# A change to a kernel

A Trainium2 kernel in raw Bass. Each change is traced through the code before it is run; then its result is given, and at the end why.

## The inputs

From the reference program:

~~~python
D_MODEL = 1024
BATCH = 1
SEQ = 1024
DEPTH = 2
DEC_BATCH = 1
DEC_SEQ = 64
PAST_LEN = 1024
CHUNK = 64
Q_BLOCK = 128
FOX_HEADS = 8
FOX_HD = 64
FOX_W = FOX_HEADS * FOX_HD
FOX_SCALE = FOX_HD ** -0.5
SWA_HEADS = 8
SWA_KV_HEADS = 2
SWA_GROUP = SWA_HEADS // SWA_KV_HEADS
SWA_HD = 64
SWA_W = SWA_HEADS * SWA_HD
SWA_KV_W = SWA_KV_HEADS * SWA_HD
SWA_SCALE = SWA_HD ** -0.5
SWA_WINDOW = 128
SWA_BACK_CHUNKS = SWA_WINDOW // CHUNK
SWA_KEEP = SWA_WINDOW
MIX_W = FOX_W + SWA_W
IN_SPLITS = (FOX_W, 2 * FOX_W, 3 * FOX_W, 3 * FOX_W + FOX_HEADS, 3 * FOX_W + FOX_HEADS + SWA_W, 3 * FOX_W + FOX_HEADS + SWA_W + SWA_KV_W)
IN_COLS = 3 * FOX_W + FOX_HEADS + SWA_W + 2 * SWA_KV_W
N_MEM = 256
MEM_HEADS = 4
MEM_HD = 128
MEM_W = MEM_HEADS * MEM_HD
MEM_SCALE = MEM_HD ** -0.5
D_FF = 2816
CONV_W = 3
ROPE_THETA = 10000.0
EPS = 1e-6
NEG = -1e30
kernel_name = 'hymba_fox_swa_sink_convglu_stream_step'
~~~

The reference program's inputs, by name, type and shape:

~~~text
x_prompt: float32 [1, 1024, 1024]
x_sample: float32 [1, 64, 1024]
mem_prompt: float32 [1, 256, 1024]
cache_fox_k: float32 [2, 1, 1024, 8, 64]
cache_fox_v: float32 [2, 1, 1024, 8, 64]
cache_fox_logf: float32 [2, 1, 1024, 8]
cache_swa_k: float32 [2, 1, 128, 2, 64]
cache_swa_v: float32 [2, 1, 128, 2, 64]
cache_mem_k: float32 [2, 1, 256, 4, 128]
cache_mem_v: float32 [2, 1, 256, 4, 128]
state_conv: float32 [2, 1, 2, 2816]
ln_mix: float32 [2, 1024]
w_in: float32 [2, 1024, 2312]
b_f: float32 [2, 8]
swa_sinks: float32 [2, 8]
w_out: float32 [2, 1024, 1024]
ln_mem: float32 [2, 1024]
ln_memtok: float32 [2, 1024]
w_mq: float32 [2, 1024, 512]
w_mk: float32 [2, 1024, 512]
w_mv: float32 [2, 1024, 512]
w_mo: float32 [2, 512, 1024]
ln_ffn: float32 [2, 1024]
w_up: float32 [2, 1024, 5632]
w_conv: float32 [2, 3, 2816]
b_conv: float32 [2, 2816]
w_down: float32 [2, 2816, 1024]
ln_final: float32 [1024]
~~~

## The kernel

This version passes the check below. Parts that the changes do not touch are left out, as marked.

~~~python
from contextlib import ExitStack, contextmanager
import numpy as np
import concourse.bass as bass
from concourse import mybir
F32 = mybir.dt.float32
F32R = mybir.dt.float32r
ACT = mybir.ActivationFunctionType
ALU = mybir.AluOpType
ds = bass.ds
DEPTH, D, SEQ, DEC, PAST = 2, 1024, 1024, 64, 1024
T = SEQ + DEC
KT = D // 128
FOX_H, HD = 8, 64
SWA_H, SWA_KV = 8, 2
PAIRS = FOX_H // 2
MEM, MEM_H = 256, 4
# ... lines 17 to 19 left out
KEEP = 128
EPS = 1e-6
NEG = -1e30
# ... lines 23 to 45 left out
    def at(self, kind, more=0, scale=1):
        value = self.n[kind] * scale + more
        for turn, per in self.loops:
            if per[kind]:
                value = turn * (per[kind] * scale) + value
        return value
# ... lines 52 to 65 left out
    def add(self, kind, k=1):
# ... lines 67 to 74 left out
    before = dict(place.n)
# ... lines 76 to 78 left out
    place.n = dict(before)
# ... lines 80 to 83 left out
    place.n = {k: before[k] + turns * per[k] for k in before}
# ... lines 85 to 89 left out
    for _, v in held:
# ... lines 91 to 93 left out
    where, at = {}, [0]
# ... lines 95 to 164 left out
FIRST_OF = {key: n for n, (key, _) in reversed(list(enumerate(HALVES)))}
def encoder_step(nc, xT, memT, slabs, layer_c, final_c, clogf, swa_tail_k, swa_tail_v,
                 o_y, o_fk, o_fv, o_lf, o_sk, o_sv, o_mk, o_mv, o_cv, o_tk, o_tv):
    ctx = ExitStack()
    with ctx:
        def sem(name):
            return ctx.enter_context(nc.semaphore(name))
        at = [(nc.sbuf_base + 31) // 32 * 32]
        def here(name, shape, dt, offset):
            return nc.alloc_sbuf_tensor_at(name, shape, dt, offset=offset)
        def sb(name, shape, dt=F32):
            size = 4 * int(np.prod(shape[1:]))
            offset = at[0]
            at[0] = offset + (size + 31) // 32 * 32
            return here(name, shape, dt, offset)
        XT = sb("XT", [128, KT, T])
        HH0 = at[0]
        HH, HL = (sb(n, [128, KT, T], F32R) for n in ("HH", "HL"))
# ... lines 183 to 194 stand in the diff
        one = sb("one", [128, 1])
        LCS = sb("LCS", [128, DEPTH, N_LC])
        R = sb("R", [128, T])
        FC = sb("FC", [128, KT])
        NSK = sb("NSK", [128, SWA_H + PAIRS])
        RM = sb("RM", [128, MEM])
        CO = sb("CO", [128, FT * 4])
# ... lines 202 to 209 stand in the diff
        KH0, VH0 = at[0], at[0] + 2 * 4 * T
        KH, KL = (sb(n, [128, T], F32R) for n in ("KH", "KL"))
        VH, VL = (sb(n, [128, 9 * 128], F32R) for n in ("VH", "VL"))
        T32 = sb("T32", [128, T])
        XR0 = at[0]
        XR = sb("XR", [128, 3, T])
        PR0 = at[0]
        PR = sb("PR", [128, 3, T])
        PT0 = at[0]
        PTH, PTL = (sb(n, [128, 3, 512], F32R) for n in ("PTH", "PTL"))
        assert at[0] <= nc.sbuf_top, (at[0], nc.sbuf_top)
        MSH, MSL = G0H[:, 1, 0:MEM], G0L[:, 1, 0:MEM]
        ACC = here("ACC", [128, T], F32, PT0)
        SQ = [here(f"SQ{i}", [128, T], F32, o) for i, o in enumerate((PR0, PR0 + 4 * T, PR0 + 8 * T, PT0 + 4 * T, XR0 + 8 * T))]
        SQS = len(SQ)
        SQ_MO = [here(f"SQM{i}", [128, T], F32, o)[:] for i, o in enumerate((KH0, KH0 + 4 * T, VH0, VH0 + 4 * 1152))] + [SQ[4][:]]
        SQ = [t[:] for t in SQ]
        SH, SL = QH, QL
        MSQ = [here(f"MSQ{i}", [128, MEM], F32, PT0 + 4 * MEM * i) for i in range(KT)]
        MACC = MSQ[0]
# ... lines 230 to 235 stand in the diff
        CLF = here("CLF", [8, PAST], F32, VH0 + 4 * 1152)
# ... lines 237 to 243 stand in the diff
        G_ROWS = [(G0H[:, r, :], G0L[:, r, :]) for r in range(2)]
        MR = here("MR", [128, KT, MEM], F32, XR0)
# ... lines 246 to 255 stand in the diff
        GP = here("GP", [128, 2, T + 4], F32, U0 + 16 * T)
        YY = here("YY", [128, 2, T + 4], F32, U0 + 16 * T + 8 * (T + 4))
        assert U0 + 16 * T + 16 * (T + 4) <= PR0
        YT = here("YT", [128, KT, T], F32, HH0)
        GH, GL = [G0H, G1H], [G0L, G1L]
        MEM_ROWS = [G_ROWS[0], G_ROWS[1], (GXH[:], GXL[:]), (QH[:], QL[:])]
# ... lines 262 to 270 left out
        c_ident = nc.inline_tensor(np.eye(128, dtype=np.float32), name="c_ident").ap()
        c_causal = nc.inline_tensor(np.where(k[:, :128] > q, NEG, 0).astype(np.float32), name="c_causal").ap()
        c_tail = nc.inline_tensor(np.where(k[:, :DEC] > q % DEC, NEG, 0).astype(np.float32), name="c_tail").ap()
        seen = np.where(q < 64, k < 192, k >= 64)
        c_band = nc.inline_tensor(np.where(seen, 0, NEG).astype(np.float32), name="c_band").ap()
        x_in = [sem(f"x_in{i}") for i in range(KT)]
        ident_in, const_in, mem_in, const_ok, memset_ok = (sem(n) for n in ("ident_in", "const_in", "mem_in", "const_ok", "memset_ok"))
# ... lines 278 to 288 left out
        p_used = sem("p_used")
# ... lines 290 to 297 left out
        bias_in, trig_in, swap_in, roped = sem("bias_in"), sem("trig_in"), [sem("swap_in0"), sem("swap_in1")], sem("roped")
# ... lines 299 to 311 left out
        def over_tile(place, op, last_reader=False):
            s = place.bank_set()
            for src, a, b in parts(s):
                ins = op(src, a, b)
                if last_reader:
                    ins.then_inc(third_free if a == 768 else free[s], 1)
            return ins
        def probs(st, k, a, b):
            return PR[:, k, a:b] if st["kind"] in ("fox", "fox_s") else PW[:, k, a:b]
# ... lines 321 to 377 left out
        def fox_steps(pair):
# ... lines 379 to 381 left out
            for h in range(2):
                order += [(1 - h if k % 2 else h, b) for k, b in enumerate(blocks)]
            for h, b in order:
# ... lines 385 to 394 left out
                steps.append(dict(kind="fox", h=h, blocks=b, width=sum(widths), heads=len(b),
                                  pieces=[("set", 512 * k, starts[k], n, XR[:, h, 0:n], big, None)
                                          for k, n in enumerate(widths)],
                                  groups=[tiles[a:a + 4] for a in range(0, len(tiles), 4)], plan=plan,
                                  outs=[(64 * h, 64, 0, 64 * h, b[0] * 128, 128 * len(b))], scale=FOX_SCALE))
            tiles = [(j * 128, 128) for j in range(PAST // 128)]
            steps.insert(0, dict(kind="fox_s", pair=pair, width=PAST + DEC, heads=1,
                              pieces=[("set", 0, 0, PAST, XR[:, 2, 0:PAST], big, None),
                                      ("group", 0, PAST, DEC, XR[:, 2, PAST:T], NM1, None)],
                              groups=[tiles[0:4], tiles[4:8], [(PAST, DEC)]],
                              outs=[(64 * h, 64, 64 * h, 64 * h, SEQ, DEC) for h in range(2)], scale=FOX_SCALE))
            return with_rows(steps, G_ROWS[pair % 2])
        def swa_steps():
            rows = WINDOW_ROWS + G_ROWS
            return [st for pair in range(PAIRS) for st in with_rows(pair_steps(pair), rows[pair])]
        def pair_steps(pair):
            steps = []
            kv = 64 * (pair // 2)
# ... lines 413 to 427 stand in the diff
            return [st for head in range(MEM_H) for st in with_rows(head_steps(head), MEM_ROWS[head])]
        def head_steps(head):
            steps = [dict(kind="mem", i=i, head=head, width=2 * MEM, heads=2,
                          pieces=[("set", 512 * h, MEM * h, MEM, zero[:].to_broadcast([128, MEM]), big, None) for h in range(2)],
                          groups=[[(MEM * h + 128 * j, 128) for j in range(MEM // 128) for h in range(2)]],
                          plan=both(MEM // 128, head * 2),
                          outs=[(0, 128, 0, 0, i * 256, 256)], scale=MEM_SCALE) for i in range(NB // 2)]
            steps.insert(0, dict(kind="mem_s", head=head, width=MEM, heads=1,
                              pieces=[("set", 0, 0, MEM, zero[:].to_broadcast([128, MEM]), big, None)],
# ... lines 437 to 442 stand in the diff
            whole = [j for j, (_, rows) in enumerate(tiles) if rows == 128]
            areas = [(128, 0, 128 * len(whole))] if whole else []
            return areas + [(rows, 128 * j, 128) for j, (_, rows) in enumerate(tiles) if rows < 128]
# ... lines 446 to 452 stand in the diff
            load(0)
            load(1)
            for kt in range(KT):
# ... lines 456 to 462 stand in the diff
                sp.wait_ge(w_ready, n - 3)
                load(n)
            for l in range(DEPTH):
                sp.dma_start(o_tk[l], swa_tail_k[l]).then_inc(out_done, 16)
                sp.dma_start(o_tv[l], swa_tail_v[l]).then_inc(out_done, 16)
            sp.wait_ge(out_done, 16 * (2 * DEPTH + KT))
            sp.wait_ge(lf_out, 16 * DEPTH)
            sp.wait_ge(k32_out, 16 * DEPTH)
            sp.wait_ge(t32_out, 16 + 16 * DEPTH * (2 * PAIRS + 3))
            sp.wait_ge(co_out, 16 + 16 * DEPTH)
        @block.gpsimd
        def _(pool):
            pool.memset(zero[:], 0.0).then_inc(memset_ok, 1)
# ... lines 476 to 478 left out
            def split(n):
# ... lines 480 to 483 left out
                pool.tensor_tensor(WH[:, s, :], RAW[:, s, :], zero[:, 0:1].to_broadcast([128, HALF]), ALU.add).then_inc(w_hi, 1)
# ... lines 485 to 490 left out
        def _(pe0):
            place = Place()
            pe0.wait_ge(const_ok, 3)
            pe0.sem_inc(p_used, 3)
# ... lines 495 to 498 left out
            def mm(pe, *a, **k):
                ins = pe.matmul(*a, **k)
                state["last"], state["bare"] = ins, not owed
                if owed:
                    ins.then_inc(owed.pop(0), 1)
# ... lines 504 to 514 left out
            def at(s, c):
                return THIRD if c == 2 else s * 1024 + c * 512
# ... lines 517 to 672 left out
            def stat(pe):
                pe.wait_ge(stat_ready, place.at("norm", 1))
                pe.wait_ge(g_free, place.at("group", 2))
                pe.wait_ge(o_free, place.at("step", 1))
# ... lines 677 to 687 left out
            def value_tiles(pe, src, tiles_of, rows_of, filled):
                pe.wait_ge(*filled)
                for tiles in tiles_of:
                    wait_apart(pe, const_ok, 5, [(g_free, place.at("group", 1))])
                    b = 6 + place.n["group"] % 2
                    for j, tile in enumerate(tiles):
                        rows = rows_of(tile)
# ... lines 695 to 701 left out
            def scores(pe, st):
# ... lines 703 to 722 left out
                elif st["kind"] == "swa":
# ... lines 724 to 726 left out
                    pe.wait_ge(keys_ready, place.at("layer", 2, 2))
# ... lines 728 to 732 left out
                elif st["kind"] == "swa_s":
                    slot = slab(pe, ("win", st["pair"]))
                    st["slot"] = slot
                    product(o, KEEP, QSH[:], QSL[:], WH[:, slot, 0:KEEP], WL[:, slot, 0:KEEP])
                    kv = st["pair"] // 2
                    pe.wait_ge(keys_ready, place.at("layer", 1, 2))
                    product(o + KEEP, DEC, QSH[:], QSL[:], KSH[:, kv, :], KSL[:, kv, :])
                elif st["kind"] == "mem":
# ... lines 741 to 751 left out
                if st["kind"] == "fox_s":
# ... lines 753 to 756 left out
                    product(b, DEC, QSH[:], QSL[:], KH[:, SEQ:T], KL[:, SEQ:T], tail_mask_r)
                    signal(g_full, now=True)
                    place.add("group")
            def transposes(pe, st, s):
                pe.wait_ge(p_ready, place.at("step", s + 1))
                for tiles in st["groups"]:
                    wait_apart(pe, const_ok, 5, [(g_free, place.at("group", 1))])
# ... lines 764 to 770 stand in the diff
                signal(p_used)
            def values(pe, st, s, ring):
                o = OUTS
                pe.wait_ge(o_free, place.at("step", s + 1))
                tile = 0
                n_tiles = sum(len(g) for g in st["groups"])
                for gi, tiles in enumerate(st["groups"]):
# ... lines 778 to 780 left out
                    if st["kind"] == "fox_s" and gi < 2:
                        held_slot = slab(pe, ("cv", st["pair"]))
                    for j, (col, rows) in enumerate(tiles):
                        out, n, q0, first, last = o, 128, 0, tile == 0, tile == n_tiles - 1
                        if "plan" in st:
                            if st["plan"][tile] is None:
# ... lines 787 to 791 left out
                        elif st["kind"] == "fox_s" and rows < 128:
                            v = [x[0:rows, tile * 128:(tile + 1) * 128] for x in (VH, VL)]
                        elif st["kind"] == "fox_s":
                            v = [x[:, held_slot, j * 128:(j + 1) * 128] for x in (WH, WL)]
                        elif st["kind"] == "swa_s":
                            if tile == 0:
                                v = [x[:, st["slot"], KEEP:2 * KEEP] for x in (WH, WL)]
                            else:
                                v = [x[0:rows, 8 * 128:9 * 128] for x in (VH, VL)]
                        else:
                            c = MEM + tile * 128
                            v = [x[:, st["slot"], c:c + 128] for x in (WH, WL)]
                            n, q0 = DEC, 64
                        p = [x[0:rows, slot, j * 128 + q0:j * 128 + q0 + n] for x in (PTH, PTL)]
# ... lines 806 to 839 left out
            def layer(pe, l):
# ... lines 841 to 845 left out
                for pair in range(PAIRS):
# ... lines 847 to 853 left out
                    if pair == 1:
                        pe.wait_ge(o_free, place.at("step", 1))
# ... lines 856 to 860 left out
                pe.wait_ge(o_free, place.at("step", 1))
# ... lines 862 to 864 left out
                pe.wait_ge(o_free, place.at("step", 1))
# ... lines 866 to 870 left out
                pe.wait_ge(o_free, place.at("step", 1))
                down(pe, MEM_ROWS[2:], [("mo", 1, 0), ("mo", 1, 1)])
                def up(pe, f, fresh=None):
                    for r in range(2):
                        project(pe, ("gate", f + r), HH, HL, CH, fresh if r == 0 else None)
                        if r == 0 and fresh is not None:
# ... lines 877 to 893 left out
                place.add("layer")
            for l in range(DEPTH):
                layer(pe0, l)
            stat(pe0)
        def wait_all_read(eng, place):
            eng.wait_ge(free[0], place.uses_of(0, 1))
            eng.wait_ge(free[1], place.uses_of(1, 1))
        def wait_read(eng, place):
# ... lines 902 to 911 stand in the diff
            act0.sem_inc(t32_out, 16)
            act0.sem_inc(co_out, 16)
            def copy(act, out, in_):
                return act.activation(out, in_, ACT.Copy)
            def wait_own(act, ins):
                ins.then_inc(act_self, 1)
                place.add("self")
                act.wait_ge(act_self, place.at("self"))
            def hi(act, pieces):
                for out, in_ in pieces:
                    ins = copy(act, out, in_)
                ins.then_inc(hi_done, 1)
# ... lines 924 to 932 left out
            def group_hi(act, tiles_areas, out):
                act.wait_ge(g_full, place.at("group", 1))
                b = (6 + place.n["group"] % 2) * 512
                hi(act, [(out[0:rows, c:c + n], PS[0:rows, b + c:b + c + n]) for rows, c, n in tiles_areas])
                place.add("group")
            def value_groups(act, groups, rows_of, first=0):
                for tiles in groups:
                    areas = group_areas([(0, rows_of(t)) for t in tiles])
                    group_hi(act, areas, VH[:, (first + tiles[0]) * 128:])
            def residual(act, m, gains, squares):
                if gains is not None:
                    act.activation(HH[:, m, :], XT[:, m, :], ACT.Copy, scale=gains[:, m:m + 1]).then_inc(hi_done, 1)
# ... lines 945 to 951 left out
            def inverse_rms(act):
# ... lines 953 to 955 left out
                wait_own(act, act.activation(R[:, 768:T], PS[:, STAT[2]:STAT[2] + T - 768], ACT.Ln, bias=eps[:]))
                act.activation(R[:], R[:], ACT.Exp, scale=-0.5).then_inc(rms_ready, 1)
# ... lines 958 to 966 left out
            def memory_rms(act):
                s = place.bank_set()
                wait_full(act, place)
                wait_own(act, act.activation(RM[:], PS[:, s * 1024:s * 1024 + MEM], ACT.Ln, bias=eps[:]))
                act.activation(RM[:], RM[:], ACT.Exp, scale=-0.5).then_inc(free[s], 1)
                place.add("use")
            def memory_tile(act, kt):
                if kt == 0:
                    act.wait_ge(mem_in, place.at("layer", 32, 16))
                act.activation(MH[:, kt, :], MR[:, kt, :], ACT.Copy, scale=LC[0][:, C_TOK + kt:C_TOK + kt + 1]).then_inc(hi_done, 1)
            def attention(act, steps, fill, before, hooks):
# ... lines 978 to 984 left out
                for s in range(n + 3):
# ... lines 986 to 988 left out
                    if 2 <= s < n + 2:
                        for tiles in steps[s - 2]["groups"]:
# ... lines 991 to 995 left out
                    if s < n:
                        st = steps[s]
                        wait_read(act, place)
                        place.add("use")
                        if st["kind"] == "fox_s":
# ... lines 1001 to 1010 stand in the diff
                        ins.then_inc(e_ready, 1)
                    if s >= 3:
                        act.wait_ge(o_full, place.at("step", s - 2))
                        hi(act, [(steps[s - 3]["rows"][0][g:g + k, t:t + m], PS[p:p + k, OUTS + c:OUTS + c + m])
# ... lines 1015 to 1020 left out
                place.add("step", n)
                ring[0] = 0
            ring = [0]
            def down(act, gains=None, last=False, squares=SQ):
                for m in range(KT):
                    if gains is not None or last:
# ... lines 1027 to 1030 left out
                if gains is not None or last:
                    split_sums(act)
            def rope_swap(act, base, k):
                for g in range(4):
                    p, w = 32 * g, 32 * (g ^ 1)
                    act.dma_start((RX, RXB)[k][p:p + 32, :], base[w:w + 32, :]).then_inc(swap_in[k], 16)
# ... lines 1037 to 1043 left out
            def layer(act, l):
# ... lines 1045 to 1049 left out
                wait_own(act, act.activation(FZ[:], FZ[:], ACT.Identity, bias=LC[0][0:8, C_BF:C_BF + 1]))
                wait_own(act, act.activation(FA[:], FZ[:], ACT.Abs))
                wait_own(act, act.activation(FA[:], FA[:], ACT.Exp, scale=-1.0))
                act.activation(FA[:], FA[:], ACT.Ln, bias=one[0:8, :]).then_inc(ln_done, 1)
                if l == 0:
                    memory_squares(act)
                act.wait_ge(lf_ready, place.at("layer", 1))
                act.dma_start(o_lf[l], FL[:]).then_inc(lf_out, 16)
                act.wait_ge(c_ready, place.at("layer", 1))
                act.dma_start(decays, C8[:]).then_inc(c_stored, 16)
                def biases(pair):
                    wait_all_read(act, place)
                    act.wait_ge(c_stored, place.at("layer", 16, 16))
                    act.wait_ge(lf_out, place.at("layer", 16, 16))
                    for h in range(2):
                        row = decays[pair * 2 + h:pair * 2 + h + 1, :]
                        act.dma_start(XR[:, h, 0:SEQ], row[:, 0:SEQ].to_broadcast([128, SEQ])).then_inc(bias_in, 16)
                        act.dma_start(XR[64 * h:64 * h + 64, 2, :], row[:, SEQ:N_C8].to_broadcast([64, T])).then_inc(bias_in, 16)
# ... lines 1068 to 1071 left out
                def trig():
                    wait_all_read(act, place)
                    act.dma_start(XR[:, 0, :], cos_t).then_inc(trig_in, 16)
                    act.dma_start(XR[:, 1, :], sin_t).then_inc(trig_in, 16)
# ... lines 1076 to 1083 left out
                for pair in range(PAIRS):
                    def own_values():
                        value_groups(act, V_GROUPS, lambda t: 128 if t < NB else DEC)
# ... lines 1087 to 1098 left out
                        hooks |= {n - 1: lambda: biases(pair + 1), n: lambda: keys(pair + 1, parts_filled)}
                        before[n + 2] = next_queries
                    else:
                        hooks[n - 1] = trig
                    attention(act, fox_steps(pair), fox_fill(pair), before, hooks)
# ... lines 1104 to 1109 stand in the diff
                act.dma_start(o_sk[l], XR[:, 2, SEQ - KEEP:T]).then_inc(k32_out, 16)
                hi(act, [(KH[:], XR[:, 2, :])])
                act.wait_ge(roped, place.at("rope", 2))
                hi(act, [(QH[:], QLS)])
                filled(act)
# ... lines 1115 to 1117 left out
                act.wait_ge(low_keys, place.at("layer", 1))
                for own, src in ((KSH, KH), (KSL, KL)):
                    for h in range(2):
                        for kv in range(2):
                            ins = copy(act, own[64 * h:64 * h + 64, kv, :], src[64 * kv:64 * kv + 64, SEQ:T])
                ins.then_inc(keys_ready, 1)
                filled(act)
                store_t32(act, o_sv[l], SEQ - KEEP, T)
# ... lines 1126 to 1131 left out
                for out, src in ((XKH, KH), (XKL, KL)):
                    for h in range(2):
                        ins = copy(act, out[64 * h:64 * h + 64], src[64 - 64 * h:128 - 64 * h, :])
                ins.then_inc(keys_ready, 1)
                def memory_tokens():
                    act.wait_ge(k32_out, place.at("layer", 16, 16))
# ... lines 1138 to 1141 left out
                hooks = {-1: lambda: value_groups(act, V_GROUPS, lambda t: 128 if t < NB else DEC),
# ... lines 1143 to 1165 left out
                act.wait_ge(co_out, place.at("layer", 16, 16))
# ... lines 1167 to 1194 left out
                place.add("layer")
            for l in range(DEPTH):
                layer(act0, l)
# ... lines 1198 to 1202 left out
        def _(dve0):
            place = Place()
            dve0.sem_inc(free[0], 1)
            dve0.sem_inc(free[1], 1)
            dve0.sem_inc(third_free, 1)
            dve0.sem_inc(g_free, 2)
            dve0.sem_inc(o_free, 1)
# ... lines 1210 to 1223 stand in the diff
                ins.then_inc(dve_self, 1)
                place.add("self")
                dve.wait_ge(dve_self, place.at("self"))
            def lo(dve, pieces):
                dve.wait_ge(hi_done, place.at("hi", 1))
                place.add("hi")
                for out, in_, high in pieces:
                    ins = dve.tensor_tensor(out, in_, high.bitcast(F32), ALU.subtract)
                return ins
            def fill(dve, out, stored=True):
# ... lines 1234 to 1236 left out
                over_tile(place, lambda src, a, b: dve.tensor_tensor(like(out, a, b), src, like(R, a, b), ALU.mult),
                          last_reader=True)
                place.add("use")
            def part_out(dve, part):
                dve.wait_ge(part_full, place.at("part", 1))
                place.add("part")
                if part[0] == "tile":
                    _, _, c, out = part
# ... lines 1245 to 1247 left out
                    dve.tensor_tensor({"T32": T32[:], "QL": QLS}[out][:, a:b], PS[:, THIRD:THIRD + b - a], R[:, a:b], ALU.mult)\
                        .then_inc(third_free, 1)
                elif part[0] == "down":
                    _, _, m, c, _ = part
                    a, b = CH[c]
                    dve.tensor_tensor(XT[:, m, a:b], PS[:, THIRD:THIRD + b - a], XT[:, m, a:b], ALU.add).then_inc(third_free, 1)
                else:
                    _, kind, m = part
                    if kind == "mk":
                        dve.wait_ge(t32_out, place.at("store", 16, 16))
                    out = T32 if kind == "mk" else RX
# ... lines 1259 to 1270 left out
            def sample_queries(dve, high=QH, low=QL):
                wait_all_read(dve, place)
                for out, src in ((QSH, high), (QSL, low)):
                    for h in range(2):
                        r = slice(64 * h, 64 * h + 64)
                        ins = dve.tensor_copy(out[r, r], src[r, SEQ:T].bitcast(F32))
                ins.then_inc(attn_ready, 1)
                place.add("attn")
            def residual_lo(dve, m, gains):
                dve.wait_ge(hi_done, place.at("hi", 1))
                place.add("hi")
                dve.scalar_tensor_tensor(HL[:, m, :], XT[:, m, :], gains[:, m:m + 1], HH[:, m, :].bitcast(F32),
                                         ALU.mult, ALU.subtract).then_inc(h_ready, 1)
# ... lines 1284 to 1301 left out
            def memory_lo(dve, kt):
                dve.wait_ge(hi_done, place.at("hi", 1))
                place.add("hi")
                dve.scalar_tensor_tensor(ML[:, kt, :], MR[:, kt, :], LC[0][:, C_TOK + kt:C_TOK + kt + 1],
                                         MH[:, kt, :].bitcast(F32), ALU.mult, ALU.subtract).then_inc(h_ready, 1)
            def attention(dve, steps, fill, before, hooks):
                n = len(steps)
                def parts_out(s, gap):
                    for part in ended(fill, s, gap):
                        part_out(dve, part)
                def norm(j):
# ... lines 1313 to 1324 stand in the diff
                if -1 in hooks:
                    hooks[-1]()
                for s in range(n + 3):
                    if s < n:
                        st = steps[s]
                        o = place.bank_set() * 1024
                        waits = [(full[place.bank_set()], place.set_count(1))]
                        if s == 0 and st["kind"] == "fox_s":
                            place.add("bias")
                            waits.append((bias_in, place.at("bias", 0, 64)))
# ... lines 1335 to 1340 stand in the diff
                                src, sig = PS[:, o + c:o + c + m], free[place.bank_set()]
                            else:
                                g = (6 + place.n["group"] % 2) * 512
                                wait_apart(dve, memset_ok, 4, [(g_full, place.at("group", 1)),
# ... lines 1345 to 1347 left out
                            half_max = st["kind"] == "fox_s" and j == 0
                            acc = NM1[:] if half_max else NM[:, s % 3, heads:heads + 1]
                            ins = dve.tensor_tensor_reduce(probs(st, s % 3, p, p + m), src, bias, -st["scale"], start[:],
                                                           ALU.add, ALU.min, acc)
                            heads += not half_max
                            if half_max or j == len(st["pieces"]) - 1:
                                ins.then_inc(sig, 1)
# ... lines 1355 to 1361 left out
                    if 2 <= s < n + 2:
                        for tiles in steps[s - 2]["groups"]:
# ... lines 1364 to 1367 left out
                    if s >= 3:
                        high, low = steps[s - 3]["rows"]
# ... lines 1370 to 1374 left out
                place.add("step", n)
                ring[0] = 0
            ring = [0]
            def down(dve, gains=None, last=False, squares=SQ, between={}):
                for m in range(KT):
# ... lines 1380 to 1383 left out
                    if gains is not None and m >= 1:
# ... lines 1385 to 1391 left out
                if gains is not None:
                    residual_lo(dve, KT - 1, gains)
                    add_squares(dve, 3, KT - 1, squares)
                if last:
                    add_squares(dve, KT - 1, KT - 1)
                if gains is not None or last:
# ... lines 1398 to 1404 stand in the diff
                dve.tensor_tensor(out, swapped[:], base, ALU.add).then_inc(roped, 1)
                place.add("rope")
            LC = [LCS[:, 0, :]]
            dve0.wait_ge(lc_in, 16)
            for kt in range(KT):
                dve0.wait_ge(x_in[kt], 16)
                residual_lo(dve0, kt, LC[0][:, C_MIX:C_MIX + KT])
                if kt > 1:
                    add_squares(dve0, kt - 1, kt - 1)
            add_squares(dve0, KT - 1, KT - 1)
            split_sums(dve0)
            masks(dve0)
            def layer(dve, l):
# ... lines 1418 to 1420 left out
                over_tile(place, lambda src, a, b: dve.tensor_tensor(like(FZ, a, b), src[0:8], like(R[0:8, :], a, b), ALU.mult),
                          last_reader=True)
                place.add("use")
                wait_own(dve, dve.tensor_scalar(NSK[:], LC[0][:, C_SINK:C_STATE], -1.0, None, ALU.mult))
                dve.wait_ge(ln_done, place.at("layer", 1))
                dve.scalar_tensor_tensor(FL[:], FZ[:], 0.0, FA[:], ALU.min, ALU.subtract).then_inc(lf_ready, 1)
                dve.wait_ge(lf_ready, place.at("layer", 1))
                dve.wait_ge(clf_in, place.at("layer", 16, 16))
                dve.tensor_tensor_scan(C8[:, 0:SEQ], one[0:8, :].to_broadcast([8, SEQ]), FL[:, 0:SEQ], 0.0, ALU.mult, ALU.add)
                wait_own(dve, dve.tensor_tensor_scan(C8[:, SEQ:SEQ + PAST], one[0:8, :].to_broadcast([8, PAST]), CLF[:], 0.0,
                                                     ALU.mult, ALU.add))
                wait_own(dve, dve.tensor_tensor_scan(C8[:, SEQ + PAST:N_C8], one[0:8, :].to_broadcast([8, DEC]), FL[:, SEQ:T],
                                                     C8[:, SEQ + PAST - 1:SEQ + PAST], ALU.mult, ALU.add))
                dve.tensor_scalar(C8[:], C8[:], -1.0 / FOX_SCALE, None, ALU.mult).then_inc(c_ready, 1)
# ... lines 1435 to 1462 left out
                def low_queries(p):
                    dve.wait_ge(roped, place.at("layer", 2 + p, PAIRS + 1))
# ... lines 1465 to 1477 left out
                dve.wait_ge(k32_out, place.at("layer", 16, 16))
# ... lines 1479 to 1504 left out
                for r in range(2):
                    ins = dve.memset(GP[:, r, 0:2], 0.0)
                wait_own(dve, ins)
                await_rms(dve)
                def gates(dve, f, g):
                    for r in range(2):
# ... lines 1511 to 1517 left out
                        dve.tensor_tensor(GP[:, r, 2:770].rearrange("p (c n) -> p c n", c=2), parts(s)[1][0],
                                          like(R, 0, 768), ALU.mult).then_inc(free[s], 1)
# ... lines 1520 to 1525 left out
                        wait_own(dve, dve.scalar_tensor_tensor(y, GP[:, r, 1:T + 3], w[1], y, ALU.mult, ALU.add))
                        dve.scalar_tensor_tensor(y, GP[:, r, 2:T + 4], w[2], y, ALU.mult, ALU.add).then_inc(conv_done, 1)
# ... lines 1528 to 1532 left out
                        wait_own(dve, dve.tensor_tensor(y4, y4, R[:, SEQ:T], ALU.mult))
                        wait_full(dve, place)
                        dve.tensor_tensor(y3, PS[:, THIRD:THIRD + SEQ - 768], y3, ALU.mult)
                        dve.tensor_tensor(y4, PS[:, THIRD + SEQ - 768:THIRD + T - 768], y4, ALU.mult).then_inc(third_free, 1)
                        dve.tensor_tensor(y2, parts(s)[1][0], y2, ALU.mult).then_inc(free[s], 1)
# ... lines 1538 to 1554 left out
            await_rms(dve0)
# ... lines 1556 to 1620 left out
def _layer_constants(x, l):
# ... lines 1622 to 1627 left out
    sinks = x["swa_sinks"][l]
    c.append(np.broadcast_to(sinks, (128, SWA_H)))
    c.append(np.repeat(sinks.reshape(PAIRS, 2).T, 64, axis=0))
# ... lines 1631 to 1636 left out
def kernel(**inputs):
# ... lines 1638 to 1644 left out
    data = {
        "xT": feature_major(tokens),
        "memT": feature_major(x["mem_prompt"][0]),
        "slabs": np.concatenate([_layer_slabs(x, l) for l in range(DEPTH)]),
        "layer_c": np.stack([_layer_constants(x, l) for l in range(DEPTH)]),
        "final_c": x["ln_final"].reshape(KT, 128).T,
# ... lines 1651 to 1665 left out
    def heads(a, n, hd, tokens):
# ... lines 1667 to 1681 left out
~~~

## The check

Each version is built for the chip and then run in the instruction-level simulator with its race detector on. The run must end, and the outputs must be finite and agree with the reference within bounds. A version can fail by a data race, a semaphore race, a deadlock, NaN or inf, wrong values, a read of memory that it has not written, or a refusal by the build. The simulator fills memory that was never written with NaN and refuses most reads of bytes that still belong to an earlier tile.

## Change 1, to the kernel above

~~~diff
--- before.py
+++ after.py
@@ -183,12 +183,12 @@
         RAW = sb("RAW", [128, 4, HALF])
         WH, WL = (sb(n, [128, 4, HALF], F32R) for n in ("WH", "WL"))
         G0H, G0L = (sb(n, [128, 2, T], F32R) for n in ("G0H", "G0L"))
-        ident = sb("ident", [128, 128])
+        ident0 = at[0]
         ident_r = sb("ident_r", [128, 128], F32R)
+        ident = here("ident", [128, 128], F32, ident0)
         mean_r = sb("mean_r", [128, 128], F32R)
         causal_r = sb("causal_r", [128, 128], F32R)
         tail_mask_r = sb("tail_mask_r", [128, DEC], F32R)
-        band = sb("band", [128, 256])
         zero = sb("zero", [128, 1])
         big = sb("big", [128, 1])
         eps = sb("eps", [128, 1])
@@ -202,8 +202,8 @@
         NM = sb("NM", [128, 3, 2])
         NM1 = sb("NM1", [128, 1])
         SM = sb("SM", [128, 3, 2])
-        ES = sb("ES", [128, 3, 2])
         RC = sb("RC", [128, 3, 2])
+        DG = sb("DG", [128, 2, 2, 128])
         QSH, QSL = (sb(n, [128, 128], F32R) for n in ("QSH", "QSL"))
         U0 = at[0]
         QH, QL = (sb(n, [128, T], F32R) for n in ("QH", "QL"))
@@ -230,6 +230,7 @@
         assert 4 * N_C8 <= 8 * T and XR0 + 4 * KT * MEM <= PR0
         causal = here("causal", [128, 128], F32, VH0)
         tail_mask = here("tail_mask", [128, DEC], F32, VH0 + 4 * 128)
+        ident_at = here("ident_at", [128, 128], F32, VH0 + 4 * (128 + DEC))
         FZ = here("FZ", [8, T], F32, KH0)
         FA = here("FA", [8, T], F32, KH0 + 4 * T)
         FL = here("FL", [8, T], F32, VH0)
@@ -237,7 +238,8 @@
         C8 = here("C8", [8, N_C8], F32, PR0)
         RXB = here("RXB", [128, T], F32, VH0)
         STAGES = [here(f"ST{i}", [128, T], F32, o)[:] for i, o in enumerate((PR0, PT0, XR0 + 8 * T))]
-        KSH, KSL = (here(n, [128, 2, DEC], F32R, PR0 + 4 * (1536 + T) + 4 * i * 2 * DEC) for i, n in enumerate(("KSH", "KSL")))
+        WIDE = 1544
+        KSH, KSL = (here(n, [128, 2, DEC], F32R, PR0 + 4 * (WIDE + T) + 4 * i * 2 * DEC) for i, n in enumerate(("KSH", "KSL")))
         XKH, XKL = HH[:, 0, :], HL[:, 0, :]
         WINDOW_Q = [(QH[:], QL[:])] + [(HH[:, p, :], HL[:, p, :]) for p in range(1, PAIRS)]
         WINDOW_ROWS = [(HH[:, p, :], HL[:, p, :]) for p in (4, 5)]
@@ -246,10 +248,11 @@
         MEM_AT = 4 * T * (KT - MEM_TILES)
         MH = here("MH", [128, KT, MEM], F32R, HH0 + MEM_AT)
         ML = here("ML", [128, KT, MEM], F32R, HH0 + 4 * T * KT + MEM_AT)
-        PW = here("PW", [128, 3, 512], F32, PR0)
-        RX = here("RX", [128, T], F32, PR0 + 4 * 1536)
+        PW = here("PW", [128, 3, 514], F32, PR0)
+        RX = here("RX", [128, T], F32, PR0 + 4 * WIDE)
+        band = here("band", [128, 256], F32, PR0 + 4 * (WIDE + T + 4 * DEC))
         QLS, MQLS = (here(n, [128, T], F32, o)[:] for n, o in (("QLS", U0 + 4 * T), ("MQLS", XR0 + 4 * T)))
-        GXH, GXL = here("GXH", [128, T], F32R, XR0 - 4 * T), here("GXL", [128, T], F32R, PR0 + 4 * 1536)
+        GXH, GXL = here("GXH", [128, T], F32R, XR0 - 4 * T), here("GXL", [128, T], F32R, PR0 + 4 * WIDE)
         MQH, MQL = (here(n, [128, T], F32R, XR0 + 4 * T * i) for i, n in enumerate(("MQH", "MQL")))
         QUERIES = [(QH, QL), (MQH, MQL)]
         G1H, G1L = (here(n, [128, 2, T], F32R, U0 + i * 8 * T) for i, n in enumerate(("G1H", "G1L")))
@@ -413,15 +416,15 @@
             for i in range(NB):
                 n = 128 if i == 0 else 256
                 steps.append(dict(kind="swa", i=i, pair=pair, width=512, heads=2,
-                                  pieces=[("set", 512 * h, 256 * h, n, band[:, 256 - n:256],
+                                  pieces=[("set", 512 * h, 257 * h + 256 - n, n, band[:, 256 - n:256],
                                            NSK[:, 2 * pair + h:2 * pair + h + 1], 2 * pair + h) for h in range(2)],
-                                  groups=[[(256 * h + 128 * j, 128) for j in range(n // 128) for h in range(2)]],
+                                  groups=[[(257 * h + 256 - n + 128 * j, 128) for j in range(n // 128) for h in range(2)]],
                                   plan=both(n // 128, max(0, i - 1)),
                                   outs=[(kv, 64, 128 * h, 64 * h, i * 128, 128) for h in range(2)], scale=FOX_SCALE))
             steps.insert(0, dict(kind="swa_s", pair=pair, width=KEEP + DEC, heads=1,
-                              pieces=[("set", 0, 0, KEEP + DEC, zero[:].to_broadcast([128, KEEP + DEC]),
+                              pieces=[("set", 0, DEC, KEEP + DEC, zero[:].to_broadcast([128, KEEP + DEC]),
                                        NSK[:, SWA_H + pair:SWA_H + pair + 1], SWA_H + pair)],
-                              groups=[[(0, 128), (128, DEC)]],
+                              groups=[[(DEC, 128), (DEC + 128, DEC)]],
                               outs=[(kv, 64, 64 * h, 64 * h, SEQ, DEC) for h in range(2)], scale=FOX_SCALE))
             return steps
         def mem_steps():
@@ -437,6 +440,13 @@
                               groups=[[(0, 128), (128, 128)]],
                               outs=[(0, 128, 0, 0, SEQ, DEC)], scale=MEM_SCALE))
             return steps
+        def step_areas(st):
+            if st["heads"] == 1:
+                a, sink = st["pieces"][0][2], st["pieces"][0][6]
+                return [(a, a + st["width"] + (sink is not None))]
+            return [(p, p + n + (sink is not None)) for _, _, p, n, _, _, sink in st["pieces"]]
+        def head_of(st, col):
+            return [a <= col < b for a, b in step_areas(st)].index(True)
         V_GROUPS = [[0, 1, 2], [3, 4], [5, 6], [7, 8]]
         MEMORY_GROUPS = [[0, 1, 2, 3], [4, 5, 6, 7]]
         def group_areas(tiles):
@@ -446,7 +456,7 @@
         @block.sync
         def _(sp):
             sp.dma_start(LCS[:, :, :], layer_c.rearrange("l p n -> p l n")).then_inc(lc_in, 16)
-            sp.dma_start(ident[:], c_ident).then_inc(ident_in, 16)
+            sp.dma_start(ident_at[:], c_ident).then_inc(ident_in, 16)
             def load(n):
                 l, place = divmod(n, LAYER_SLABS)
                 sp.dma_start(RAW[:, n % 4, :], slabs[l * N_SLABS + HALVES[place][1]]).then_inc(raw_in[n % 4], 16)
@@ -456,7 +466,7 @@
                 sp.dma_start(XT[:, kt, :], xT[:, kt, :]).then_inc(x_in[kt], 16)
             load(2)
             load(3)
-            for a, b in ((causal, c_causal), (tail_mask, c_tail), (band, c_band), (FC, final_c)):
+            for a, b in ((causal, c_causal), (tail_mask, c_tail), (FC, final_c)):
                 sp.dma_start(a[:], b).then_inc(const_in, 16)
             sp.dma_start(MR[:, :, :], memT).then_inc(mem_in, 16)
             for n in range(4, DEPTH * LAYER_SLABS):
@@ -764,7 +774,7 @@
                     b = 6 + place.n["group"] % 2
                     for j, (col, rows) in enumerate(tiles):
                         mm(pe, PS[0:rows, b * 512 + j * 128:b * 512 + (j + 1) * 128],
-                           probs(st, s % 3, col, col + rows), ident[:], start=True, stop=True)
+                           probs(st, s % 3, col, col + rows), DG[:, s % 2, head_of(st, col), :], start=True, stop=True)
                     signal(g_full, now=True)
                     held_groups.append(place.at("group", 3))
                     place.add("group")
@@ -902,10 +912,6 @@
             eng.wait_ge(free[place.bank_set()], place.set_count(2))
         def wait_full(eng, place):
             eng.wait_ge(full[place.bank_set()], place.set_count(1))
-        def step_areas(st):
-            if st["heads"] == 1:
-                return [(0, st["width"])]
-            return [(p, p + n) for _, _, p, n, _, _, _ in st["pieces"]]
         @block.scalar
         def _(act0):
             place = Place()
@@ -1001,10 +1007,6 @@
                             act.wait_ge(g_free, place.at("group", 3))
                             place.add("group")
                         for h, (a, b) in enumerate(step_areas(st)):
-                            sink = st["pieces"][h][6]
-                            if sink is not None:
-                                act.activation(ES[:, s % 3, h:h + 1], NSK[:, sink:sink + 1], ACT.Exp,
-                                               bias=NM[:, s % 3, h:h + 1], scale=-1.0)
                             p = probs(st, s % 3, a, b)
                             ins = act.activation(p, p, ACT.Exp,
                                                  bias=NM[:, s % 3, h:h + 1], scale=-1.0, accum_out=SM[:, s % 3, h:h + 1])
@@ -1104,6 +1106,7 @@
                     if pair == 1:
                         down(act)
                 parts_filled(act)
+                act.dma_start(band[:], c_band).then_inc(trig_in, 16)
                 rope_swap(act, T32, 0)
                 rope_swap(act, QLS, 1)
                 act.wait_ge(roped, place.at("rope", 1))
@@ -1210,14 +1213,14 @@
             dve0.sem_inc(conv_done, 2)
             dve0.sem_inc(co_taken, 2)
             dve0.wait_ge(ident_in, 16)
-            dve0.tensor_copy(ident_r[:], ident[:]).then_inc(const_ok, 1)
-            dve0.tensor_scalar(mean_r[:], ident[:], 0.0, 1.0 / D, ALU.mult, ALU.add).then_inc(const_ok, 1)
+            dve0.tensor_copy(ident_r[:], ident_at[:]).then_inc(const_ok, 1)
+            dve0.tensor_scalar(mean_r[:], ident_at[:], 0.0, 1.0 / D, ALU.mult, ALU.add).then_inc(const_ok, 1)
             dve0.memset(QSH[:].bitcast(F32), 0.0).then_inc(dve_self, 1)
             dve0.memset(QSL[:].bitcast(F32), 0.0).then_inc(const_ok, 1)
             dve0.wait_ge(memset_ok, 4)
             place.add("self")
             def masks(dve):
-                dve.wait_ge(const_in, 64)
+                dve.wait_ge(const_in, 48)
                 dve.tensor_copy(causal_r[:], causal[:]).then_inc(const_ok, 1)
                 dve.tensor_copy(tail_mask_r[:], tail_mask[:]).then_inc(const_ok, 1)
             def wait_own(dve, ins):
@@ -1313,12 +1316,14 @@
                     st, k = steps[j], j % 3
                     dve.wait_ge(e_ready, place.at("step", j + 1))
                     h = st["heads"]
-                    if st["pieces"][0][6] is not None:
-                        wait_own(dve, dve.tensor_tensor(SM[:, k, 0:h], SM[:, k, 0:h], ES[:, k, 0:h], ALU.add))
+                    if j + 1 >= n:
+                        dve.wait_ge(p_used, place.at("step", j + 2))
                     wait_own(dve, dve.reciprocal(RC[:, k, 0:h], SM[:, k, 0:h]))
-                    for i, (a, b) in enumerate(step_areas(st)):
-                        p = probs(st, k, a, b)
-                        ins = dve.tensor_scalar(p, p, RC[:, k, i:i + 1], None, ALU.mult)
+                    if h == 1:
+                        ins = dve.tensor_scalar(DG[:, j % 2, 0, :], ident[:], RC[:, k, 0:1], None, ALU.mult)
+                    else:
+                        ins = dve.tensor_tensor(DG[:, j % 2, :, :], ident[:].unsqueeze(1).to_broadcast([128, 2, 128]),
+                                                RC[:, k, :].unsqueeze(2).to_broadcast([128, 2, 128]), ALU.mult)
                     ins.then_inc(p_ready, 1)
                 parts_out(-1, 0)
                 parts_out(-1, 1)
@@ -1335,6 +1340,11 @@
                         if s >= 3:
                             waits.append((p_used, place.at("step", s + 1)))
                         wait_apart(dve, memset_ok, 4, waits)
+                        if st["kind"] == "swa":
+                            sinks = PW[:, s % 3, :].rearrange("p (h n) -> p h n", h=2)[:, :, 256]
+                            dve.tensor_copy(sinks, NSK[:, 2 * st["pair"]:2 * st["pair"] + 2])
+                        elif st["kind"] == "swa_s":
+                            dve.tensor_copy(PW[:, s % 3, 256:257], NSK[:, SWA_H + st["pair"]:SWA_H + st["pair"] + 1])
                         heads = 0
                         for j, (where, c, p, m, bias, start, _) in enumerate(st["pieces"]):
                             if where == "set":
@@ -1398,7 +1408,7 @@
                     split_sums(dve)
             def rope(dve, base, k, nth, out):
                 swapped = (RX, RXB)[k]
-                dve.wait_ge(trig_in, place.at("layer", 32, 32))
+                dve.wait_ge(trig_in, place.at("layer", 48, 48))
                 dve.wait_ge(swap_in[k], place.at("layer", 64 * (nth + 1), 64 * (3 - k)))
                 dve.tensor_tensor(base, base, XR[:, 0, :], ALU.mult)
                 wait_own(dve, dve.tensor_tensor(swapped[:], swapped[:], XR[:, 1, :], ALU.mult))
~~~

### Trace

1. Hunks in order.
- `ident` becomes an F32 alias of `ident_r`; `band` leaves the bump area.
- `ES` goes; `DG` [128,2,2,128] is added.
- `ident_at` sits at VH0+4*192.
- `WIDE` = 1544 moves `KSH/KSL`, `RX` and `GXL`; `PW` gets 514 columns; `band` moves into the PR area.
- `swa` and `swa_s` pieces and groups get new columns. `step_areas` moves and counts a sink column; `head_of` is new.
- Sync: `ident_at` is loaded, and `band` leaves the `const_in` list.
- PE transposes use `DG` as moving operand.
- ACT: the sink exp is removed; a `band` DMA on `trig_in` is added.
- DVE: constants read `ident_at`; `const_in` 48; `norm` builds `DG` with an extra `p_used` wait; sink copies are added; `trig_in` 48 per layer.

2. Space. Every `sb` line is printed. HALF is not; the slices of a slab end at 512, so take 512. XT 34816, HH/HL 69632, RAW 8192, WH/WL 16384, G0 17408: 146432. ident_r, mean_r, causal_r, tail_mask_r add 1792: 148224. zero, big, eps, one: 128. R 4352, FC 32, NSK 64, RM 1024, CO 352 (22 tiles): 154176. NM, NM1, SM, RC: 128. DG 2048, QSH/QSL 1024: 157376. QH/QL 8704, KH/KL 8704, VH/VL 9216, T32 4352, XR 13056, PR 13056, PTH/PTL 12288: 226752, plus LCS = 8*N_LC. Against 224 KiB = 229376 that leaves 2624 bytes for LCS and the base. Gains, sinks, taps and state suggest about 180 constants, near 1450 bytes. The change itself grows by 2048 - 512 - 1024 - 32 = 480 bytes. N_LC and the base are not printed, so this is likely to fit but not proven.

3. PR area layout, in words from PR0. PW ends at 3*514 = 1542, below 1544. RX and GXL span 1544..2632. KSH 2632..2760, KSL 2760..2888. `band` starts at 1544+1088+256 = 2888 and ends at 3144, within 3*1088 = 3264. No overlap among the buffers live during the window attention.

4. `ident` aliasing. Is the F32 view valid when `norm` reads it? `dve0.tensor_copy(ident_r[:], ident_at[:])` writes those bytes once, as 1.0 and 0.0, which survive F32R rounding. `ident_at` is filled by the DMA counted in `ident_in`, and DVE waits for 16. Its words 192..320 from VH0 are clear of causal (0..128), tail_mask (128..192) and CLF (1152 on). FL at VH0 is written later by DVE itself, after the constants were read. PE got `ident` under `const_ok` 3 and `transposes` now takes `DG`. Closed.

5. `const_in`. Loads are now causal, tail_mask and FC, 3*16 = 48, and the wait is 48. Another wait on it is not printed.

6. Window columns. i=0: n=128, head 0 starts at 128 and its area is 128..257; head 1 starts at 257+128 = 385, area 385..514. i>0: areas 0..257 and 257..514. The rearrange with h=2 gives rows of 257, so `[:, :, 256]` is columns 256 and 513: exactly the sink columns. Groups for n=256 are columns 0, 257, 128, 385, and `head_of` gives 0, 1, 0, 1, the same order as `both(...)` had. `swa_s`: piece 64..256, sink 256, area from a=64 to 64+192+1 = 257; groups (64,128) and (192,64). All tile columns lie in an area, so `.index(True)` finds one. For mem the areas are 256h..256h+256; for fox_s 0..1088 contains tile 1024. Closed.

7. Sink arithmetic. PW holds -scale*(score+bias); NM is the minimum started at NSK = -sink. ACT computes exp(-PW+NM). Column 256 holding -sink yields exp(sink-max), and `accum_out` over the area adds it, replacing the ES add. The exponent is at most 0, so nothing overflows. The removed ES write had one reader, also removed.

8. Sink copy ordering. The DVE copy follows `wait_apart(... waits)`, which from s=3 includes `p_used` at s+1. p_used starts at 3, so s+1 means steps 0..s-3 were transposed, and slot s%3 is free. ACT sees the copy through the increment on the last `tensor_tensor_reduce`. DVE's queue is strict FIFO by the Trainium skill's PSUM page; does that cover completion of the earlier copy? The skill's VectorE page says the next op does not start until the pipe empties, though it denies that this alone is a visibility fence for a read on the same engine. The reader here is on ACT behind the completion of a later, longer reduction, and the two write disjoint columns. No same-engine read of the sink column exists. NSK itself was finished by `wait_own`.

9. DG contents. PE forms probs^T @ diag(1/sum), so out[k,q] = p[q,k]*RC[q], the normalised transpose. Both operands are fp32 in SBUF. For h=2 the DVE product broadcasts ident over heads and RC over columns, shape [128,2,128]; all inputs start at partition 0. RC is fenced by `wait_own`. For h=1 only DG[:, ., 0, :] is written, and `head_of` returns 0. Legal and initialised.

10. DG reuse. `norm(j)` writes slot j%2, last read by transposes(j-2). The call is left out, but the guard `if j + 1 >= n` fits norm(s-1) in iteration s. There the s-wait, for s>=3, requires p_used >= j+2, meaning steps 0..j-2 are done. For j=n-1 the added wait asks n+1: steps 0..n-3 done. For j=0 or 1 of a new attention, DVE has already consumed every group of the previous one behind ACT's `g_full`, so both slots are free. Could the tail wait hang? `signal(p_used)` may ride a later matmul, but transposes(n-3) and the work before transposes(n-2) need only DVE output from iterations up to n-1. At the latest, the mm of transposes(n-2) carries it, released by norm(n-2). No cycle.

11. P slots. DVE no longer rewrites P; PE reads ACT's exponentials. e_ready then p_ready orders ACT, DVE, PE. PE never loads the sink column.

12. `band` DMA. It overwrites PR[:,2,712:968], which fox steps use. Before issuing, ACT has passed the last step's `free` (DVE scores), its `g_full` (PE transposes, attached to a matmul) and `o_full`. The reader waits `trig_in` 48 in `rope`, before the window scores. Two trig loads plus one give 48 per layer; only the full sum is waited on, so completion order does not matter. Does anything overwrite it between? RX and KSH stay below 2888; MSQ lies at PT0 and MR ends before PR0. Squares at PR0+8T follow the window attention, and layer 1 reloads the table. DVE's last band read precedes the `free` that ACT waits for before it writes squares.

13. Weighing. No fault was found. The riskiest new access is the `DG` write at the tail, closed by `dve.wait_ge(p_used, place.at("step", j + 2))`; next are the band load into recycled PR bytes, closed by what ACT has passed before it and, for its reader, by the 48 count, and the space total, with N_LC unseen. The forecast is that the version runs and agrees with the reference.

Verdict before the run: it passes the check (chance of passing: 83 in 100).

### Result

The version read memory that it had not written, or went out of bounds.

~~~text
RuntimeError: Attempt to read data for sbuf tensor ident_58 (id: 15) accessed memory that's potentially conflicting with
  - ident_r_57 (line 174, 
~~~

## Trying a fix

The message, cut after "(line 174,", names the read tensor `ident_58` and the conflicting tensor `ident_r_57`. Change 1 placed both at offset `ident0`. The only printed write to those bytes is `dve0.tensor_copy(ident_r[:], ident_at[:])`, so they belong to `ident_r`. Nothing writes through `ident`; then `norm` reads it to build `DG`, in both the `h == 1` and the two-head branch. Step 4 of the trace weighed the values and the order, but not the owner. The line that set this off is `ident = here("ident", [128, 128], F32, ident0)`. The repair can supply an F32 reading of `ident_r` itself. Making `ident` a bitcast at its definition keeps the saved space and also serves any use left out. The other new aliases, `ident_at` and `band`, are loaded by DMA and read under their own names.

~~~diff
--- before.py
+++ after.py
@@ -184,7 +184,6 @@
         WH, WL = (sb(n, [128, 4, HALF], F32R) for n in ("WH", "WL"))
         G0H, G0L = (sb(n, [128, 2, T], F32R) for n in ("G0H", "G0L"))
-        ident0 = at[0]
         ident_r = sb("ident_r", [128, 128], F32R)
-        ident = here("ident", [128, 128], F32, ident0)
+        ident = ident_r[:].bitcast(F32)
         mean_r = sb("mean_r", [128, 128], F32R)
         causal_r = sb("causal_r", [128, 128], F32R)
@@ -1321,7 +1320,7 @@
                     wait_own(dve, dve.reciprocal(RC[:, k, 0:h], SM[:, k, 0:h]))
                     if h == 1:
-                        ins = dve.tensor_scalar(DG[:, j % 2, 0, :], ident[:], RC[:, k, 0:1], None, ALU.mult)
+                        ins = dve.tensor_scalar(DG[:, j % 2, 0, :], ident, RC[:, k, 0:1], None, ALU.mult)
                     else:
-                        ins = dve.tensor_tensor(DG[:, j % 2, :, :], ident[:].unsqueeze(1).to_broadcast([128, 2, 128]),
+                        ins = dve.tensor_tensor(DG[:, j % 2, :, :], ident.unsqueeze(1).to_broadcast([128, 2, 128]),
                                                 RC[:, k, :].unsqueeze(2).to_broadcast([128, 2, 128]), ALU.mult)
                     ins.then_inc(p_ready, 1)
~~~

Both reads now go through the tensor that the copy wrote, in the form the kernel already uses for `high.bitcast(F32)`, so the named conflict should go. The bytes, offsets and semaphore counts stay the same. The main risk is a later fault that the early stop hid: the recycled `band` bytes, the `trig_in` count if a left-out wait uses it, or the reuse of `DG`. The trace's arguments on these hold on recount, which favours a pass. Chance of passing: 80 in 100.

The patched version passed the check.

The run confirms the owner fault and the single-name cure; it was not run on a chip. The program still reads the same bytes in the same order, so the patch only quiets the ownership check. It gives up no overlap and no part of the change. That nothing writes through `ident` rests partly on left-out lines.

## Why change 1 failed

The rule that decides the case is in the check as stated: most reads are refused when their bytes still belong to another tile, whatever values they hold. Two allocations over one range are two tensors, while a `bitcast` is a view of one. Before the change, `ident = sb("ident", [128, 128])` had its own bytes, and `sp.dma_start(ident[:], c_ident)` wrote them under the name that the transposes read.

On a chip an operand is a start address with steps and counts, as the Trainium skill's SBUF page says, and 1.0 and 0.0 were written there by an earlier DVE instruction. This fault would not harm a chip run (not run).

The trace in hindsight. Step 4 went wrong. It quoted the right write and answered "Is the F32 view valid when `norm` reads it?" by value and byte range, calling `ident` a view. It is a separate tensor, since `here` calls `nc.alloc_sbuf_tensor_at`. The question to ask was which name wrote the bytes. Printed neighbours show the accepted form: `high.bitcast(F32)` in `lo` and `QSH[:].bitcast(F32)` in the memset. Step 9's "Legal and initialised" repeats the mistake for the `DG` inputs.

Step 13's "No fault was found" falls with step 4. The patched version kept the rest of the change and passed.

To carry over. When a change gives one SBUF range a second name through `alloc_sbuf_tensor_at`, find a write under the name that is read, with no later write through the other name to the bytes before the read; a write through the other allocation does not count for this checker, while a `bitcast` of the same tensor does.
